# A change to a kernel

A Trainium2 kernel in raw Bass. Each change is traced through the code before it is run; then its result is given, and at the end why.

## The inputs

From the reference program:

~~~python
D_MODEL = 1024
BATCH = 1
SEQ = 256
DEPTH = 4
DEC_BATCH = 8
DEC_SEQ = 8
PAST_LEN = 2048
PAGE_SIZE = 128
N_MIXERS = 3
N_SGU_LAYERS = (DEPTH + 2) // 3
N_RET_LAYERS = (DEPTH + 1) // 3
N_GLA_LAYERS = DEPTH // 3
SGU_CHUNK = 128
SGU_WIDTH = D_MODEL
SGU_GROUPS = 4
RET_HEADS = 4
RET_DK = D_MODEL // RET_HEADS
RET_DV = 2 * D_MODEL // RET_HEADS
RET_CHUNK = 128
ROPE_BASE = 10000.0
GLA_HEADS = 4
GLA_DK = D_MODEL // 2 // GLA_HEADS
GLA_DV = D_MODEL // GLA_HEADS
GLA_GATE_RANK = 16
GLA_TAU = 16.0
GLA_CHUNK = 64
PEER_HEADS = 8
PEER_NKEYS = 128
PEER_EXPERTS = PEER_NKEYS * PEER_NKEYS
PEER_QDIM = 256
PEER_TOPK = 16
PEER_BLOCK = 256
DN_ALPHA = (2.0 * DEPTH) ** 0.25
DN_BETA = (8.0 * DEPTH) ** -0.25
LN_EPS = 1e-5
kernel_name = 'hybrid_sgu_retnet_gla_peer_step'
F32 = jnp.float32
~~~

The reference program's inputs, by name, type and shape:

~~~text
x_prompt: float32 [1, 256, 1024]
x_sample: float32 [8, 8, 1024]
state_ret: float32 [1, 8, 4, 256, 512]
state_gla: float32 [1, 8, 4, 128, 256]
sgu_w_in: float32 [2, 1024, 2048]
sgu_b_in: float32 [2, 2048]
sgu_v_g: float32 [2, 1024]
sgu_v_b: float32 [2, 1024]
sgu_w_s: float32 [2, 4, 128, 128]
sgu_b_s: float32 [2, 4, 128]
sgu_w_out: float32 [2, 1024, 1024]
ret_w_in: float32 [1, 1024, 6144]
ret_gn_g: float32 [1, 2048]
ret_w_out: float32 [1, 2048, 1024]
gla_w_in: float32 [1, 1024, 3088]
gla_w_a2: float32 [1, 16, 512]
gla_b_a: float32 [1, 512]
gla_rms_g: float32 [1, 256]
gla_w_out: float32 [1, 1024, 1024]
peer_w_q: float32 [4, 1024, 2048]
peer_keys_a: float32 [4, 128, 128]
peer_keys_b: float32 [4, 128, 128]
peer_u: float32 [4, 16384, 1024]
peer_v: float32 [4, 16384, 1024]
ln_g: float32 [4, 2, 1024]
ln_b: float32 [4, 2, 1024]
~~~

## The kernel

This version passes the check below. Parts that the changes do not touch are left out, as marked.

~~~python
from collections import namedtuple
from contextlib import ExitStack, contextmanager
import numpy as np
import concourse.bass as bass
from concourse import mybir
F32 = mybir.dt.float32
F16 = mybir.dt.float16
U32 = mybir.dt.uint32
ALU = mybir.AluOpType
ACT = mybir.ActivationFunctionType
AX = mybir.AxisListType.X
D = 1024
KT = D // 128
PROMPT, NB, LS = 256, 8, 8
SAMPLE = NB * LS
T = PROMPT + SAMPLE
ROWS = [128, 128, SAMPLE]
TILES = [(0, 128), (128, 128), (256, SAMPLE)]
DEPTH = 4
PAST = 2048
H = 4
EPS = 1e-5
ALPHA = (2.0 * DEPTH) ** 0.25
GROUP = 512
# ... lines 25 to 30 stand in the diff
LOWEST = -3.0e38
Job = namedtuple("Job", "col kind dest func bias scale width")
def ret_log_decay():
    return np.log1p(-np.exp2(-5.0 - np.arange(H))).astype(np.float32)
def shape_constants():
    f = np.float32
    def exp(x):
        return np.exp(x.astype(np.float64)).astype(f)
    pos = np.concatenate([np.arange(PROMPT), np.tile(PAST + np.arange(LS), NB)]).astype(f)
    inv = (10000.0 ** (-np.arange(0, 256, 2) / 256)).astype(f)
    ang = (pos[None, :] * inv[:, None]).astype(f)
    lg = ret_log_decay()
    step = np.concatenate([np.arange(128), np.arange(128), np.tile(np.arange(LS), NB)]).astype(f)
    size = np.concatenate([np.full(PROMPT, 128), np.full(SAMPLE, LS)]).astype(f)
    cross = exp((step + 1)[None, :] * lg[:, None])
    keep = exp((size - 1 - step)[None, :] * lg[:, None]) / f(16)
    rel = np.arange(128)[None, :] - np.arange(128)[:, None]
    decay = np.where(rel >= 0, exp(np.maximum(rel, 0).astype(f)[None] * lg[:, None, None]) / f(16), 0).astype(f)
# ... lines 49 to 62 left out
    rows = np.ones((128, 1), f)
    return {
        "c_cos": np.cos(ang.astype(np.float64)).astype(f),
        "c_sin": np.sin(ang.astype(np.float64)).astype(f),
        "c_cross": (rows[:, None] * cross[None]).astype(f),
# ... lines 68 to 72 left out
        "c_memcol": (rows[:, None] * member.T[None]).astype(f),
        "c_levels": np.ascontiguousarray(np.stack(levels).astype(f).transpose(1, 0, 2)),
        "c_start": (rows * start[None]).astype(f),
        "c_dec": (rows[:, None] * dec[None]).astype(f),
        "c_ident": np.eye(128, dtype=f),
        "c_iota": (rows * np.arange(NK)[None]).astype(f),
        "c_ones": np.ones((1, 128), f),
    }
def build(nc, io, out):
# ... lines 82 to 88 left out
    def linker(eng, sem):
        n = [0]
        def link(ins):
            n[0] += 1
            ins.then_inc(sem, 1)
            eng.wait_ge(sem, n[0])
# ... lines 95 to 98 left out
    ps = root.enter_context(nc.psum_tensor("ps", [128, 8, 512], F32))
# ... lines 100 to 121 left out
    def emit_transpose_copies(act, s, banks):
        n = 0
        for i, (t0, r) in enumerate(TILES):
            for q in range(KT // 4):
                act.wait_ge(s.tp, n + 1)
                nc.scalar.copy(x_T[:, 4 * q:4 * q + 4, t0:t0 + r],
# ... lines 128 to 130 left out
    def emit_high_parts(act, s):
        act.wait_ge(s.tp_used, 3 * KT // 4)
        for q in range(KT // 4):
            nc.scalar.copy(x_hi[:, 4 * q:4 * q + 4, :], x_T[:, 4 * q:4 * q + 4, :]).then_inc(s.hi, 1)
    def emit_low_parts(dve, s):
        for q in range(KT // 4):
            dve.wait_ge(s.hi, q + 1)
            nc.vector.tensor_tensor(x_lo[:, 4 * q:4 * q + 4, :], x_T[:, 4 * q:4 * q + 4, :],
                                    x_hi[:, 4 * q:4 * q + 4, :], ALU.subtract)
# ... lines 140 to 161 left out
    def project_in(w, jobs):
# ... lines 163 to 168 left out
        with ExitStack() as ctx, phase("w0", "w1", "w_hi", "w_lo", "out", "out_used") as (block, s):
# ... lines 170 to 183 left out
            def _(pe):
                for n, (g, j, f) in enumerate(units):
# ... lines 186 to 191 left out
                    parts = ((w_hi, x_hi), (w_hi, x_lo), (w_lo, x_hi))
                    if j.kind == "feature":
                        m = min(128, j.width - 128 * f)
                        for k in range(KT):
                            for e, (ww, xx) in enumerate(parts):
# ... lines 197 to 199 left out
                    else:
                        t0, r = TILES[f]
                        for k in range(KT):
                            for e, (ww, xx) in enumerate(parts):
# ... lines 204 to 211 left out
            def _(act):
                def split(g):
# ... lines 214 to 217 left out
                    for k in range(0, KT, KT // 2):
                        nc.scalar.activation(w_hi[:, g % 2, k:k + KT // 2, 0:j.width],
                                             w_in[:, g % 2, k:k + KT // 2, 0:j.width], ACT.Copy, scale=W_SCALE
                                             ).then_inc(s.w_hi, 1)
                split(0)
                for n, (g, j, f) in enumerate(units):
# ... lines 224 to 229 left out
                    nc.scalar.activation(dst, ps[0:dst.shape[0], n % 6, 0:width], j.func, bias=bias,
                                         scale=j.scale / W_SCALE).then_inc(s.out_used, 1)
            @block.vector
            def _(dve):
                for g, j in enumerate(jobs):
                    for k in range(0, KT, KT // 2):
                        dve.wait_ge(s.w_hi, 2 * g + k // (KT // 2) + 1)
                        at = (slice(None), g % 2, slice(k, k + KT // 2), slice(0, j.width))
                        nc.vector.scalar_tensor_tensor(out=w_lo[at], in0=w_in[at], scalar=W_SCALE, in1=w_hi[at],
                                                       op0=ALU.mult, op1=ALU.subtract).then_inc(s.w_lo, 1)
    def job(col, kind, dest, func=None, bias=None, scale=1.0, width=GROUP):
        return Job(col, kind, dest, func or ACT.Copy, bias, scale, width)
    def project_out(w, src, kt):
        with ExitStack() as ctx, phase("w0", "w1", "w2", "w3", "hi", "lo", "src_hi", "out") as (block, s):
# ... lines 244 to 250 left out
            def _(sp):
                for k in range(kt):
                    if k >= 4:
                        sp.wait_ge(s.lo, k - 3)
                    sp.dma_start(w_in[:, k % 4, :], w[128 * k:128 * k + 128, :]).then_inc(w_sem[k % 4], 16)
            @block.scalar
            def _(act):
                for k in range(kt):
                    nc.scalar.copy(s_hi[:, k, :], src[:, k, :]).then_inc(s.src_hi, 1)
# ... lines 260 to 262 left out
                    nc.scalar.activation(w_hi[:, k % 4, :], w_in[:, k % 4, :], ACT.Copy, scale=W_SCALE
                                         ).then_inc(s.hi, 1)
            @block.vector
            def _(dve):
                for k in range(kt):
                    dve.wait_ge(s.src_hi, k + 1)
                    nc.vector.tensor_tensor(s_lo[:, k, :], src[:, k, :], s_hi[:, k, :], ALU.subtract)
                    dve.wait_ge(s.hi, k + 1)
                    nc.vector.scalar_tensor_tensor(out=w_lo[:, k % 4, :], in0=w_in[:, k % 4, :], scalar=W_SCALE,
                                                   in1=w_hi[:, k % 4, :], op0=ALU.mult, op1=ALU.subtract
                                                   ).then_inc(s.lo, 1)
            @block.tensor
            def _(pe):
                for k in range(kt):
                    pe.wait_ge(s.lo, k + 1)
# ... lines 278 to 285 left out
    def residual_norm(layer, which):
        with ExitStack() as ctx, phase("loaded", "step", "var", "std", "affine", "gain", "ready",
# ... lines 288 to 301 left out
            def _(dve):
                link = linker(dve, s.step)
# ... lines 304 to 312 left out
                for i, (t0, r) in enumerate(TILES):
# ... lines 314 to 317 left out
                    link(nc.vector.tensor_scalar(x, x, mv[0:r, i, 0:1], rs[0:r, i:i + 1], ALU.subtract, ALU.mult))
# ... lines 319 to 339 left out
    def sgu(j, layer):
        w_in, w_out = io["sgu_w_in"][j], io["sgu_w_out"][j]
        with ExitStack() as ctx:
# ... lines 343 to 380 left out
            jobs = [job(GROUP * g, "feature", lambda f, g=g: u_T[:, 4 * g + f, :], ACT.Gelu_apprx_tanh,
                        b_col[:, 4 * g:4 * g + 4]) for g in range(2)]
            jobs += [job(D + GROUP * g, "token", lambda i, g=g: v[0:ROWS[i], i, GROUP * g:GROUP * g + GROUP],
                         ACT.Gelu_apprx_tanh, b_row[:, D + GROUP * g:D + GROUP * g + GROUP]) for g in range(2)]
            project_in(w_in, jobs)
            with phase("step", "var", "std", "gain", "ready", "mix", "mix_used", "stored") as (block, s):
# ... lines 387 to 391 left out
                def _(dve):
                    link = linker(dve, s.step)
# ... lines 394 to 398 left out
                    for i, (t0, r) in enumerate(TILES):
# ... lines 400 to 403 left out
                        link(nc.vector.tensor_scalar(row, row, mv[0:r, i, 0:1], rs[0:r, i:i + 1],
                                                     ALU.subtract, ALU.mult))
# ... lines 406 to 442 left out
    def recurrent(kd, width, chunks, att, qc, qm, kp, km, dec, v, gate_T, gain, centre, state_in, state_out_p,
# ... lines 444 to 452 left out
        with ExitStack() as ctx, phase("in0", "in1", "in2", "o0", "o1", "o2", "p_out", "kv", "state",
                                       "heads", "step", "var", "std", "norm", "tp", "tp_used") as (block, s):
# ... lines 455 to 489 left out
            def _(pe):
# ... lines 491 to 505 left out
                for h in range(H):
# ... lines 507 to 509 left out
                    for i in range(2):
# ... lines 511 to 514 left out
                        for c in mine:
                            lo, hi = chunks[c][1:]
# ... lines 517 to 522 left out
                            for k in range(kd):
                                update((h, "p", c, k), kp[lo:hi, i, h, 128 * k:128 * k + 128], v[lo:hi, i, ve])
# ... lines 525 to 539 left out
            def _(dve):
                link = linker(dve, s.step)
                for h in range(H):
# ... lines 543 to 582 left out
                    for i, (t0, r) in enumerate(TILES):
                        dve.wait_ge(s.std, 3 * h + i + 1)
                        link(nc.vector.reciprocal(rs[0:r, h, i:i + 1], sd[0:r, h, i:i + 1]))
                        if centre:
                            ins = nc.vector.tensor_scalar(o_n[0:r, i, :], ps[0:r, i, 0:width], mv[0:r, h, i, 0:1],
                                                          rs[0:r, h, i:i + 1], ALU.subtract, ALU.mult)
# ... lines 589 to 605 left out
    def retention(j, layer):
        with ExitStack() as cg:
            g_T = sb("g_T", [128, 16, T], ctx=cg)
            with ExitStack() as ctx:
# ... lines 610 to 627 left out
                with ExitStack() as cq:
                    with phase("loaded", "step", "pstep", "q_rot", "k_rot", "sc", "sc_used", "kt", "kt_used", "qs"
# ... lines 630 to 648 left out
                        def rotate(tt, link, a, tmp):
# ... lines 650 to 656 left out
                            tt(a0, a0, tmp[:, 0], ALU.subtract)
                            return tt(a1, a1, tmp[:, 1], ALU.add)
                        @block.vector
                        def _(dve):
                            link = linker(dve, s.step)
# ... lines 662 to 731 left out
    def gla(j, layer):
        with ExitStack() as cg:
            g_T = sb("g_T", [128, 8, T], ctx=cg)
            with ExitStack() as ctx:
# ... lines 736 to 743 left out
                with ExitStack() as cq:
# ... lines 745 to 747 left out
                    jobs = [job(0, "feature", lambda f: q_T[:, f, :], scale=128 ** -0.5),
# ... lines 749 to 755 left out
                    with phase("loaded", "step", "z", "z_sb", "az", "ez", "l1", "cum", "dif", "mag", "ex", "lev", "sc",
# ... lines 757 to 804 left out
                        def _(act):
# ... lines 806 to 812 left out
                            nc.scalar.activation(ex[:], az[:], ACT.Exp, scale=-1.0).then_inc(s.ez, 1)
                            act.wait_ge(s.ez, 1)
                            nc.scalar.activation(dif[:], ex[:], ACT.Ln, bias=1.0).then_inc(s.l1, 1)
                            for lv in range(1, LEVELS):
# ... lines 817 to 821 left out
                                nc.scalar.activation(ex[:], dif[:], ACT.Exp, scale=-1.0 / 16).then_inc(s.ex, 1)
                            act.wait_ge(s.dif, LEVELS)
                            act.wait_ge(s.lev, LEVELS)
                            nc.scalar.activation(ex[:], dif[:], ACT.Exp, scale=-1.0 / 16).then_inc(s.ex, 1)
                            act.wait_ge(s.kdec, 1)
                            nc.scalar.activation(dif[:], cum[:], ACT.Exp, scale=1.0 / 16).then_inc(s.ex, 1)
                            nc.scalar.activation(dec[:], last_b[:], ACT.Exp, scale=1.0 / 16)
# ... lines 829 to 832 left out
                        def _(dve):
                            link = linker(dve, s.step)
# ... lines 835 to 838 left out
                            link(nc.vector.tensor_tensor(z[:], z[:], dif[:], ALU.subtract))
# ... lines 840 to 846 left out
                            def spread(b):
# ... lines 848 to 851 left out
                                return nc.vector.tensor_tensor(o, a, mid, ALU.subtract)
# ... lines 853 to 881 left out
                            for c in range(4):
                                cc = slice(64 * c, 64 * c + 64)
                                nc.vector.tensor_tensor(dif[:, :, cc], cum[:, :, cc],
                                                        cum[:, :, 64 * c + 63:64 * c + 64].to_broadcast([128, H, 64]),
                                                        ALU.subtract)
                            for h in range(H):
                                a = cum[:, h, PROMPT:T].rearrange("p (n c) -> p n c", c=LS)
                                ins = nc.vector.tensor_tensor(dif[:, h, PROMPT:T].rearrange("p (n c) -> p n c", c=LS), a,
                                                              a[:, :, LS - 1:LS].to_broadcast([128, NB, LS]),
                                                              ALU.subtract)
# ... lines 892 to 918 left out
    def peer(layer):
        with ExitStack() as ctx:
# ... lines 921 to 925 left out
            u_in = sb("u_in", [128, 2, KT, 128], ctx=ctx)
            u_hi = sb("u_hi", [128, 2, KT, 128], F16, ctx=ctx)
            u_lo = sb("u_lo", [128, 2, KT, 128], F16, ctx=ctx)
            first = sb("first", [128, QUARTER, T], ctx=ctx)
            peer_choose(layer, ea_T, eb_T, gh_T, gl_T, iota, u_in, u_hi, u_lo, first)
            peer_experts(layer, ea_T, eb_T, gh_T, gl_T, iota, u_in, u_hi, u_lo, first)
        with ExitStack() as ctx:
            y_T = sb("y_T", [128, KT, T], ctx=ctx)
            with phase("moved", "x") as (block, s):
                @block.scalar
                def _(act):
                    scale = W_SCALE / (V_SCALE * G_SCALE)
                    nc.scalar.activation(y_T[:, :, 0:PROMPT], ps[:, 0:4, :].rearrange("p a (b t) -> p (a b) t", b=2),
                                         ACT.Copy, scale=scale)
                    nc.scalar.activation(y_T[:, :, PROMPT:T], ps[:, 4, :].rearrange("p (b t) -> p b t", b=KT),
                                         ACT.Copy, scale=scale)
            with phase("x") as (block, s):
                @block.tensor
                def _(pe):
                    for i, (t0, r) in enumerate(TILES):
                        for f in range(KT):
                            nc.tensor.transpose(ps[0:r, 2 * i + f // 4, 128 * (f % 4):128 * (f % 4) + 128],
                                                y_T[:, f, t0:t0 + r], ident[:])
# ... lines 949 to 955 stand in the diff
                                       "ready", "tp", "tp_used", "hi") as (block, s):
            w_in = sb("w_in", [128, 2, KT, QW], ctx=ctx)
            w_hi = sb("w_hi", [128, 2, KT, QW], F16, ctx=ctx)
            w_lo = sb("w_lo", [128, 2, KT, QW], F16, ctx=ctx)
            q_T = sb("q_T", [128, 2 * PH, T], ctx=ctx)
            keys = sb("keys", [128, 2, NK], ctx=ctx)
            sc = sb("sc", [128, SLOTS, 4, NK], ctx=ctx)
            sc2 = sb("sc2", [128, 4, NK], ctx=ctx)
            val = sb("val", [128, 2, 2, PK], ctx=ctx)
            idx = sb("idx", [128, 2, 2, PK], U32, ctx=ctx)
            idf = sb("idf", [128, 2, 2, PK], F16, ctx=ctx)
            cand = sb("cand", [128, 2, PK, PK], ctx=ctx)
            cand2 = sb("cand2", [128, 2, PK, PK], ctx=ctx)
            hot = sb("hot", [128, 2, 2, PK, PK], F16, ctx=ctx)
            keys_no = sb("keys_no", [128, NK], ctx=ctx)
            best = sb("best", [128, 2, PK], ctx=ctx)
            ci = sb("ci", [128, 2, PK], U32, ctx=ctx)
            ij = sb("ij", [128, 2, 2, PK], U32, ctx=ctx)
# ... lines 974 to 979 left out
            w_sem, w_lo_sem, u_sem = (s.w0, s.w1), (s.w_lo0, s.w_lo1), (s.u0, s.u1)
            w_q, u_tab = io["peer_w_q"][layer], io["peer_uT"]
            Q_BANK, S_BANK, TURN, H_BANK = 0, 2, 4, 5
            def in_order(eng, blocks, heads=None, weights=None, closing=None):
                for g, (lo, hi) in enumerate(RUNS):
                    if heads:
                        heads(g)
                    if lo == 0:
                        blocks(0)
                        lo = 1
                    if hi - 1 > lo:
                        with eng.Fori(lo, hi - 1) as n:
                            blocks(n * 2)
                    if closing and g == PH // 2 - 1:
                        closing()
                    blocks(2 * hi - 2)
                    if weights:
                        weights(g)
            def by_pool(hd):
                return hd % 2 == 1 and hd > 1
# ... lines 1000 to 1006 stand in the diff
                    if hd >= 2:
                        sp.wait_ge(w_lo_sem[hd % 2], hd // 2)
                    sp.dma_start(w_in[:, hd % 2], w_q[:, QW * hd:QW * hd + QW].rearrange("(k p) n -> p k n", p=128)
                                 ).then_inc(w_sem[hd % 2], 16)
                def load_u(c, p):
                    if not early(c):
                        sp.wait_ge(s.ul, c - 1)
                    sp.dma_start(u_in[:, p], u_tab[bass.ds(c + layer * NK, 1)].rearrange("o p k e -> p (o k) e")
                                 ).then_inc(u_sem[p], 16)
                load_w(0)
                load_w(1)
                for m, name in enumerate(("peer_keys_aT", "peer_keys_bT")):
                    sp.dma_start(keys[:, m, :], io[name][layer]).then_inc(s.loaded, 16)
                sp.dma_start(keys_no[:], io["c_iota"]).then_inc(s.loaded, 16)
                load_u(0, 0)
                load_u(1, 1)
                load_w(2)
                load_w(3)
# ... lines 1025 to 1028 left out
                def blocks(c):
                    if not final(c):
                        load_u(c + 2, 0)
                        load_u(c + 3, 1)
                in_order(sp, blocks, weights=weights)
            @block.scalar
            def _(act):
                def split_w(hd):
                    p = hd % 2
                    act.wait_ge(w_sem[p], 16 * (hd // 2 + 1))
                    if by_pool(hd):
                        nc.scalar.activation(w_in[:, p], w_in[:, p], ACT.Copy, scale=W_SCALE).then_inc(s.w_sc, 1)
# ... lines 1041 to 1043 left out
                    nc.scalar.activation(w_hi[:, p], w_in[:, p], ACT.Copy, scale=1.0 if by_pool(hd) else W_SCALE
                                         ).then_inc(s.w_hi, 1)
                def scale_u(c, p):
                    act.wait_ge(u_sem[p], (c - p) * 8 + 16)
                    nc.scalar.activation(u_in[:, p], u_in[:, p], ACT.Copy, scale=U_SCALE).then_inc(s.us, 1)
                def high_u(c, p):
                    act.wait_ge(s.us, c + 1)
                    if not early(c):
                        act.wait_ge(s.h, c - 1)
                    nc.scalar.copy(u_hi[:, p], u_in[:, p]).then_inc(s.uh, 1)
# ... lines 1054 to 1067 left out
                def queries(hd):
                    for n in (2 * hd, 2 * hd + 1):
                        act.wait_ge(s.q, n + 1)
                        nc.scalar.activation(q_T[:, n, :], ps[:, Q_BANK + n % 2, 0:T], ACT.Copy,
                                             scale=1.0 / W_SCALE).then_inc(s.q_used, 1)
                def blocks(c):
                    for p in range(2):
                        if not final(c):
                            scale_u(c + p + 2, p)
                            high_u(c + p + 2, p)
                        act.wait_ge(s.h, c + p + 1)
                        nc.scalar.activation(first[:, bass.ds(c + p, 1), :].rearrange("p o t -> p (o t)"),
                                             ps[:, H_BANK + p, 0:T], ACT.Gelu_apprx_tanh, scale=1.0 / U_SCALE
                                             ).then_inc(s.gelu, 1)
                def scores(g):
                    for i, (t0, r) in enumerate(TILES):
# ... lines 1084 to 1087 left out
                        nc.scalar.copy(sc[0:r, m % SLOTS], ps[0:r, S_BANK + m % 2, :].rearrange("p (e n) -> p e n", e=4)
# ... lines 1089 to 1093 left out
                in_order(act, blocks, heads, closing=exponentials)
                for i, (t0, r) in enumerate(TILES):
                    act.wait_ge(s.tp, i + 1)
                    for m in range(3):
                        nc.scalar.copy(dsts[m][:, t0:t0 + r], ps[:, TURN, 128 * m:128 * m + r]).then_inc(s.tp_used, 1)
                act.wait_ge(s.tp_used, 9)
                nc.scalar.copy(gh_T[:], gt_T[:]).then_inc(s.hi, 1)
            @block.gpsimd
            def _(pool):
                def low_w(hd):
                    pool.wait_ge(s.w_hi, hd + 1)
                    nc.gpsimd.tensor_tensor(w_lo[:, 1], w_in[:, 1], w_hi[:, 1], ALU.subtract).then_inc(s.w_lo1, 1)
                def low_u(c, p):
                    pool.wait_ge(s.uh, c + 1)
                    nc.gpsimd.tensor_tensor(u_lo[:, p], u_in[:, p], u_hi[:, p], ALU.subtract).then_inc(s.ul, 1)
# ... lines 1109 to 1113 left out
                def blocks(c):
                    if not final(c):
                        low_u(c + 2, 0)
                        low_u(c + 3, 1)
                in_order(pool, blocks, weights=weights)
            @block.tensor
            def _(pe):
# ... lines 1121 to 1137 left out
                def blocks(c):
                    for p in range(2):
                        pe.wait_ge(s.uh, c + p + 1)
                        pe.wait_ge(s.ul, c + p + 1)
                        if not early(c):
                            pe.wait_ge(s.gelu, c + p - 1)
                        for k in range(KT):
                            dst = ps[:, H_BANK + p, 0:T]
                            nc.tensor.matmul(dst, u_hi[:, p, k, :], x_hi[:, k, :], start=(k == 0), stop=False)
                            nc.tensor.matmul(dst, u_hi[:, p, k, :], x_lo[:, k, :], start=False, stop=False)
                            last = nc.tensor.matmul(dst, u_lo[:, p, k, :], x_hi[:, k, :], start=False,
                                                    stop=(k == KT - 1))
                        last.then_inc(s.h, 1)
# ... lines 1151 to 1163 left out
                in_order(pe, blocks, heads)
# ... lines 1165 to 1173 left out
            def _(dve):
                link = linker(dve, s.step)
# ... lines 1176 to 1192 left out
                def choose(g, i):
# ... lines 1194 to 1208 left out
                    nc.vector.tensor_tensor(pick[0:r, i, 2, heads], best[0:r],
                                            best[0:r, :, 0:1].to_broadcast([r, 2, PK]), ALU.subtract
                                            ).then_inc(s.shift, 1)
                    rows = [r, 4 * PK, PK]
                    link(nc.vector.tensor_tensor(
                        hot[0:r].rearrange("p m h a b -> p (m h a) b"),
                        ijf[0:r].rearrange("p m h (k o) -> p (m h k) o", o=1).to_broadcast(rows),
                        iota[0:r, 0:PK, 0].rearrange("p (o k) -> p o k", o=1).to_broadcast(rows), ALU.is_equal))
# ... lines 1217 to 1221 left out
                def low_w(hd):
                    p = hd % 2
                    dve.wait_ge(s.w_hi, hd + 1)
                    nc.vector.scalar_tensor_tensor(out=w_lo[:, p], in0=w_in[:, p], scalar=W_SCALE, in1=w_hi[:, p],
                                                   op0=ALU.mult, op1=ALU.subtract).then_inc(w_lo_sem[p], 1)
                low_w(0)
                low_w(1)
                dve.wait_ge(s.loaded, 48)
                link(nc.vector.tensor_copy(iota[:], keys_no[:].rearrange("p (k o) -> p k o", o=1)
                                           .to_broadcast([128, NK, 2])))
                for g in range(PH // 2):
                    for i in range(3):
                        choose(g, i)
                        if i == 0 and 2 * g + 2 < PH:
                            low_w(2 * g + 2)
                for i, (t0, r) in enumerate(TILES):
                    dve.wait_ge(s.exp, i + 1)
                    link(nc.vector.tensor_reduce(tot[0:r, i], pick[0:r, i, 2], AX, ALU.add))
                    link(nc.vector.reciprocal(inv[0:r, i], tot[0:r, i]))
                    nc.vector.scalar_tensor_tensor(out=pick[0:r, i, 2], in0=pick[0:r, i, 2], scalar=G_SCALE,
                                                   in1=inv[0:r, i].rearrange("p (h o) -> p h o", o=1)
                                                   .to_broadcast([r, PH, PK]), op0=ALU.mult, op1=ALU.mult
                                                   ).then_inc(s.ready, 1)
                dve.wait_ge(s.hi, 1)
                nc.vector.tensor_tensor(gl_T[:], gt_T[:], gh_T[:], ALU.subtract)
# ... lines 1247 to 1253 stand in the diff
            v_lo = sb("v_lo", [128, 2, D], F16, ctx=ctx)
            ge = sb("ge", [128, 2, T], ctx=ctx)
            w = sb("w", [128, 2, T], ctx=ctx)
            w_hi = sb("w_hi", [128, 2, T], F16, ctx=ctx)
            w_lo = sb("w_lo", [128, 2, T], F16, ctx=ctx)
            hot_b = sb("hot_b", [128, 2, GT // 2, NK, 2], F16, ctx=ctx)
            hot = sb("hot", [128, 2, GT // 2, QUARTER, 2], F16, ctx=ctx)
            hot_hi = sb("hot_hi", [128, 2, GT // 2, QUARTER, 2], F16, ctx=ctx)
            hot_lo = sb("hot_lo", [128, 2, GT // 2, QUARTER, 2], F16, ctx=ctx)
            u_sem, v_sem = (s.u0, s.u1), (s.v0, s.v1)
            H_BANK, G_BANK = 5, 7
            def number(q, c):
                return c + QUARTER * q
# ... lines 1267 to 1277 stand in the diff
                return iota[:, k0:k0 + width].rearrange("p (o k) e -> p o k e", o=1).to_broadcast(
                    [128, GT // 2, width, 2])
            def scatter_vector(dve, q, c, p):
# ... lines 1281 to 1289 stand in the diff
                                        ).then_inc(s.rows, 1)
# ... lines 1291 to 1296 stand in the diff
            def scatter_tensor(pe, q, c, p):
                n = number(q, c)
                pe.wait_ge(s.rows, n + 1)
                pe.wait_ge(s.cols, n + 1)
                if not (q == 0 and isinstance(c, int) and c < 1):
                    pe.wait_ge(s.g_used, n)
                for e in range(GT):
                    dst = ps[:, G_BANK, QUARTER * e:QUARTER * e + QUARTER]
                    rows = hot_b[:, p, e // 2, :, e % 2]
                    nc.tensor.matmul(dst, rows, hot_hi[:, p, e // 2, :, e % 2], start=True, stop=False)
                    last = nc.tensor.matmul(dst, rows, hot_lo[:, p, e // 2, :, e % 2], start=False, stop=True)
                last.then_inc(s.g, 1)
            def scatter_scalar(act, q, c, p):
                n = number(q, c)
                act.wait_ge(s.g, n + 1)
                if q >= 2:
                    act.wait_ge(s.w, QUARTER * (q - 1))
                nc.scalar.copy(gates[:, q % 2, :, bass.ds(c * GT, GT)],
                               ps[:, G_BANK, 0:GT * QUARTER].rearrange("p (t a) -> p a t", a=QUARTER)
                               ).then_inc(s.g_used, 1)
            def load_u(sp, q, c, p):
                if u_later(q, c):
                    sp.wait_ge(s.ul, u_number(q, c) - 1)
                sp.dma_start(u_in[:, p], u_tab[bass.ds(c + (layer * NK + QUARTER * q), 1)]
                             .rearrange("o p k e -> p (o k) e")).then_inc(u_sem[p], 16)
            def load_v(sp, q, c, p):
                if later(q, c):
                    sp.wait_ge(s.vl, number(q, c) - 1)
                sp.dma_start(v_in[:, p], v_tab[bass.ds(c + (layer * NK + QUARTER * q), 1)]
                             .rearrange("o e d -> e (o d)")).then_inc(v_sem[p], 16)
            def u_high(act, q, c, p):
                act.wait_ge(u_sem[p], (u_number(q, c) - p) * 8 + 16)
# ... lines 1329 to 1334 stand in the diff
                    act.wait_ge(s.y, number(q, c) - 1)
                nc.scalar.activation(v_hi[:, p], v_in[:, p], ACT.Copy, scale=V_SCALE).then_inc(s.vh, 1)
            def u_low(dve, q, c, p):
                dve.wait_ge(s.uh, u_number(q, c) + 1)
                nc.vector.scalar_tensor_tensor(out=u_lo[:, p].rearrange("p k e -> p (k e)"),
                                               in0=u_in[:, p].rearrange("p k e -> p (k e)"), scalar=U_SCALE,
                                               in1=u_hi[:, p].rearrange("p k e -> p (k e)"), op0=ALU.mult,
                                               op1=ALU.subtract).then_inc(s.ul, 1)
            def v_low(dve, q, c, p):
                dve.wait_ge(s.vh, number(q, c) + 1)
                nc.vector.scalar_tensor_tensor(out=v_lo[:, p], in0=v_in[:, p], scalar=V_SCALE, in1=v_hi[:, p],
                                               op0=ALU.mult, op1=ALU.subtract).then_inc(s.vl, 1)
            def gelu(act, q, c, p):
                if q > 0:
                    n = number(q, c)
                    act.wait_ge(s.h, u_number(q, c) + 1)
                    if u_later(q, c):
                        act.wait_ge(s.w, n - 1)
                    nc.scalar.activation(ge[:, p], ps[:, H_BANK + p, 0:T], ACT.Gelu_apprx_tanh, scale=1.0 / U_SCALE
                                         ).then_inc(s.gelu, 1)
            def w_high(act, q, c, p):
                n = number(q, c)
                act.wait_ge(s.w, n + 1)
                if later(q, c):
                    act.wait_ge(s.y, n - 1)
                nc.scalar.copy(w_hi[:, p], w[:, p]).then_inc(s.wh, 1)
            def gate(dve, q, c, p):
# ... lines 1362 to 1367 stand in the diff
                src = ge[:, p] if q > 0 else first[:, bass.ds(c, 1), :].rearrange("p o t -> p (o t)")
                nc.vector.tensor_tensor(w[:, p], src,
                                        gates[:, q % 2, bass.ds(c, 1), :].rearrange("p o t -> p (o t)"), ALU.mult
                                        ).then_inc(s.w, 1)
            def w_low(pool, q, c, p):
                pool.wait_ge(s.wh, number(q, c) + 1)
                nc.gpsimd.tensor_tensor(w_lo[:, p], w[:, p], w_hi[:, p], ALU.subtract).then_inc(s.wl, 1)
            def product_u(pe, q, c, p):
                n = u_number(q, c)
                pe.wait_ge(s.uh, n + 1)
                pe.wait_ge(s.ul, n + 1)
                if u_later(q, c):
                    pe.wait_ge(s.gelu, n - 1)
                for k in range(KT):
                    dst = ps[:, H_BANK + p, 0:T]
                    nc.tensor.matmul(dst, u_hi[:, p, k, :], x_hi[:, k, :], start=(k == 0), stop=False)
                    nc.tensor.matmul(dst, u_hi[:, p, k, :], x_lo[:, k, :], start=False, stop=False)
                    last = nc.tensor.matmul(dst, u_lo[:, p, k, :], x_hi[:, k, :], start=False, stop=(k == KT - 1))
                last.then_inc(s.h, 1)
            def product_v(pe, q, c, p):
                n = number(q, c)
                begin = isinstance(n, int) and n == 0
                end = isinstance(n, int) and n == NK - 1
# ... lines 1391 to 1393 left out
                    for m, (vv, ww) in enumerate(((v_hi, w_hi), (v_hi, w_lo), (v_lo, w_hi))):
                        lhs = vv[:, p, 128 * f:128 * f + 128]
                        nc.tensor.matmul(ps[:, f // 2, 256 * (f % 2):256 * (f % 2) + 256], lhs, ww[:, p, 0:PROMPT],
                                         start=(begin and m == 0 and f % 2 == 0), stop=(end and m == 2),
                                         skip_group_check=True)
                        last = nc.tensor.matmul(ps[:, 4, SAMPLE * f:SAMPLE * f + SAMPLE], lhs, ww[:, p, PROMPT:T],
                                                start=(begin and m == 0 and f == 0), stop=(end and m == 2),
                                                skip_group_check=True)
                last.then_inc(s.y, 1)
            def pairs(eng, q, head, tail, pair):
                if head:
                    pair(q, 0)
                with eng.Fori(1 if head else 0, QUARTER // 2 - (1 if tail else 0)) as n:
                    pair(q, n * 2)
                if tail:
                    pair(q, QUARTER - 2)
            def each_pair(eng, pair, begin=None):
                for q in range(4):
# ... lines 1412 to 1417 stand in the diff
                at_end = isinstance(c, int) and c + p + by >= QUARTER
# ... lines 1419 to 1424 stand in the diff
                            load_u(sp, q, c + p, p)
                        load_v(sp, q, c + p, p)
                each_pair(sp, pair)
# ... lines 1428 to 1437 stand in the diff
                        if w_next(c, p):
                            gelu(act, q, c + p + 1, 1 - p)
                        if u_ahead(q, c, p, 2):
                            u_high(act, *block_at(q, c + p + 2), p)
                        if not (done and p):
                            v_high(act, q, c + p + 1, 1 - p)
                        if w_next(c, p):
                            w_high(act, q, c + p + 1, 1 - p)
                        if q < 3:
                            scatter_scalar(act, q + 1, c + p, p)
                def begin(q):
                    gelu(act, q, 0, 0)
                    w_high(act, q, 0, 0)
# ... lines 1451 to 1460 stand in the diff
                    for p in range(2):
                        if q < 3:
                            scatter_vector(dve, q + 1, c + p, p)
                        if w_next(c, p):
                            gate(dve, q, c + p + 1, 1 - p)
                        if u_ahead(q, c, p, 2):
                            u_low(dve, *block_at(q, c + p + 2), p)
                        if not (done and p):
                            v_low(dve, q, c + p + 1, 1 - p)
# ... lines 1470 to 1479 stand in the diff
                            scatter_pool(pool, q + 1, c + p, p)
                        if w_next(c, p):
                            w_low(pool, q, c + p + 1, 1 - p)
# ... lines 1483 to 1492 stand in the diff
                            product_u(pe, *block_at(q, c + p + 1), 1 - p)
                        if q < 3:
                            scatter_tensor(pe, q + 1, c + p, p)
                        product_v(pe, q, c + p, p)
                each_pair(pe, pair)
    with root:
        yield_layers = (sgu, retention, gla)
        for layer in range(DEPTH):
            yield_layers[layer % 3](layer // 3, layer)
            peer(layer)
        with phase("stored") as (block, s):
            @block.sync
            def _(sp):
                sp.dma_start(out[0].rearrange("b (i p) d -> p (b i) d", p=128), x_tok[:, 0:2, :]
                             ).then_inc(s.stored, 16)
                sp.dma_start(out[1].rearrange("b l d -> (b l) d"), x_tok[0:SAMPLE, 2, :]).then_inc(s.stored, 16)
                sp.wait_ge(s.stored, 32)
_PLAIN = ["x_prompt", "x_sample", "state_ret", "state_gla", "sgu_w_in", "sgu_b_in", "sgu_v_g", "sgu_v_b", "sgu_b_s",
# ... lines 1511 to 1536 left out
~~~

## The check

Each version is built for the chip and then run in the instruction-level simulator with its race detector on. The run must end, and the outputs must be finite and agree with the reference within bounds. A version can fail by a data race, a semaphore race, a deadlock, NaN or inf, wrong values, a read of memory that it has not written, or a refusal by the build. The simulator fills memory that was never written with NaN and refuses most reads of bytes that still belong to an earlier tile.

## Change 1, to the kernel above

~~~diff
--- before.py
+++ after.py
@@ -25,6 +25,7 @@
 LEVELS = 7
 PH, PK, NK = 8, 16, 128
 QUARTER = NK // 4
+UNDER = 28
 GT = T // QUARTER
 U_SCALE, V_SCALE, G_SCALE = 64.0, 16.0, 16.0
 W_SCALE = 64.0
@@ -949,7 +950,7 @@
         residual_norm(layer, 1)
     def peer_choose(layer, ea_T, eb_T, gh_T, gl_T, iota, u_in, u_hi, u_lo, first):
         QW = 2 * NK
-        RUNS = ((0, 2), (2, 5), (5, 8), (8, QUARTER // 2))
+        RUNS = ((0, 2), (2, 5), (5, 8), (8, UNDER // 2))
         SLOTS = 6
         with ExitStack() as ctx, phase("loaded", "w0", "w1", "w_sc", "w_hi", "w_lo0", "w_lo1", "q", "q_used", "u0", "u1", "us",
                                        "uh", "ul", "h", "gelu", "sc", "sc_sb", "free", "step", "picked", "shift", "exp",
@@ -1000,7 +1001,7 @@
             def early(c):
                 return isinstance(c, int) and c < 2
             def final(c):
-                return isinstance(c, int) and c == QUARTER - 2
+                return isinstance(c, int) and c == UNDER - 2
             @block.sync
             def _(sp):
                 def load_w(hd):
@@ -1247,7 +1248,7 @@
     def peer_experts(layer, ea_T, eb_T, gh_T, gl_T, iota, u_in, u_hi, u_lo, first):
         u_tab, v_tab = io["peer_uT"], io["peer_v"]
         with ExitStack() as ctx, phase("u0", "u1", "v0", "v1", "uh", "ul", "vh", "vl", "h", "gelu", "w", "wh", "wl",
-                                       "y", "eq", "rows", "cols", "g", "g_used") as (block, s):
+                                       "y", "eq", "rows", "cols", "g", "g_used", "us") as (block, s):
             gates = sb("gates", [128, 2, QUARTER, T], ctx=ctx)
             v_in = sb("v_in", [128, 2, D], ctx=ctx)
             v_hi = sb("v_hi", [128, 2, D], F16, ctx=ctx)
@@ -1267,11 +1268,11 @@
             def later(q, c):
                 return not (q == 0 and isinstance(c, int) and c < 2)
             def u_number(q, c):
-                return number(q, c) - QUARTER
+                return number(q, c) - UNDER
             def block_at(q, c):
                 return (q + 1, c - QUARTER) if isinstance(c, int) and c >= QUARTER else (q, c)
             def u_later(q, c):
-                return not (q == 1 and isinstance(c, int) and c < 2)
+                return not (q == 0 and u_number(q, c) < 2)
             def spread(x, width, t):
                 return x[:, t].rearrange("p (t o e) -> p t o e", o=1, e=2).to_broadcast([128, GT // 2, width, 2])
             def numbers(k0, width):
@@ -1281,9 +1282,11 @@
                 n = number(q, c)
                 t = bass.ds(c * GT, GT)
                 if later(q, c):
-                    dve.wait_ge(s.g, n - 1)
+                    dve.wait_ge(s.cols, n - 1)
                 nc.vector.tensor_tensor(hot[:, p], numbers(QUARTER * q, QUARTER), spread(ea_T, QUARTER, t),
                                         ALU.is_equal).then_inc(s.eq, 1)
+                if later(q, c):
+                    dve.wait_ge(s.g, n - 1)
                 nc.vector.tensor_tensor(hot_b[:, p], numbers(0, NK), spread(eb_T, NK, t), ALU.is_equal)
                 dve.wait_ge(s.eq, n + 1)
                 nc.vector.tensor_tensor(hot_hi[:, p], hot[:, p], spread(gh_T, QUARTER, t), ALU.mult
@@ -1291,6 +1294,8 @@
             def scatter_pool(pool, q, c, p):
                 n = number(q, c)
                 t = bass.ds(c * GT, GT)
+                if later(q, c):
+                    pool.wait_ge(s.g, n - 1)
                 pool.wait_ge(s.eq, n + 1)
                 nc.gpsimd.tensor_tensor(hot_lo[:, p], hot[:, p], spread(gl_T, QUARTER, t), ALU.mult
                                         ).then_inc(s.cols, 1)
@@ -1329,6 +1334,21 @@
                 if u_later(q, c):
                     act.wait_ge(s.h, u_number(q, c) - 1)
                 nc.scalar.activation(u_hi[:, p], u_in[:, p], ACT.Copy, scale=U_SCALE).then_inc(s.uh, 1)
+            def u_opening_scalar(act, c, p):
+                n = u_number(0, c)
+                act.wait_ge(u_sem[p], (n - p) * 8 + 16)
+                nc.scalar.activation(u_in[:, p], u_in[:, p], ACT.Copy, scale=U_SCALE).then_inc(s.us, 1)
+                act.wait_ge(s.us, n + 1)
+                if n >= 2:
+                    act.wait_ge(s.h, n - 1)
+                nc.scalar.copy(u_hi[:, p], u_in[:, p]).then_inc(s.uh, 1)
+            def gelu_opening(act, c, p):
+                act.wait_ge(s.h, u_number(0, c) + 1)
+                nc.scalar.activation(first[:, c, :], ps[:, H_BANK + p, 0:T], ACT.Gelu_apprx_tanh, scale=1.0 / U_SCALE
+                                     ).then_inc(s.gelu, 1)
+            def u_opening_pool(pool, c, p):
+                pool.wait_ge(s.uh, u_number(0, c) + 1)
+                nc.gpsimd.tensor_tensor(u_lo[:, p], u_in[:, p], u_hi[:, p], ALU.subtract).then_inc(s.ul, 1)
             def v_high(act, q, c, p):
                 act.wait_ge(v_sem[p], (number(q, c) - p) * 8 + 16)
                 if later(q, c):
@@ -1362,6 +1382,8 @@
                 n = number(q, c)
                 if q > 0:
                     dve.wait_ge(s.gelu, u_number(q, c) + 1)
+                elif isinstance(c, int) and c == 0:
+                    dve.wait_ge(s.gelu, QUARTER - UNDER)
                 dve.wait_ge(s.g_used, QUARTER * (q + 1))
                 if later(q, c):
                     dve.wait_ge(s.wl, n - 1)
@@ -1412,6 +1434,19 @@
                     if begin:
                         begin(q)
                     pairs(eng, q, q <= 1, True, pair)
+            def opening(eng, step, blocks=None):
+                starts = range(UNDER, QUARTER, 2)
+                parts = len(starts) + 1
+                bounds = [(QUARTER // 2) * i // parts for i in range(parts + 1)]
+                for i in range(parts):
+                    if i and blocks:
+                        blocks(starts[i - 1])
+                    lo = bounds[i]
+                    if i == 0:
+                        step(0)
+                        lo = 1
+                    with eng.Fori(lo, bounds[i + 1]) as n:
+                        step(n * 2)
             def w_next(c, p):
                 return not (isinstance(c, int) and c + p == QUARTER - 1)
             def u_ahead(q, c, p, by):
@@ -1419,6 +1454,8 @@
                 return at_end if q == 0 else not (q == 3 and at_end)
             @block.sync
             def _(sp):
+                for c in range(UNDER, QUARTER):
+                    load_u(sp, 0, c, c % 2)
                 def pair(q, c):
                     for p in range(2):
                         if q > 0:
@@ -1428,10 +1465,17 @@
             @block.scalar
             def _(act):
                 v_high(act, 0, 0, 0)
-                def opening(q, c):
+                def step(c):
                     scatter_scalar(act, 0, c, 0)
                     scatter_scalar(act, 0, c + 1, 1)
-                pairs(act, 0, True, False, opening)
+                def blocks(c):
+                    for p in range(2):
+                        if c + p + 2 < QUARTER:
+                            u_opening_scalar(act, c + p + 2, p)
+                        gelu_opening(act, c + p, p)
+                u_opening_scalar(act, UNDER, 0)
+                u_opening_scalar(act, UNDER + 1, 1)
+                opening(act, step, blocks)
                 def pair(q, c):
                     done = q == 3 and isinstance(c, int) and c == QUARTER - 2
                     for p in range(2):
@@ -1451,10 +1495,10 @@
                 each_pair(act, pair, begin)
             @block.vector
             def _(dve):
-                def opening(q, c):
+                def step(c):
                     scatter_vector(dve, 0, c, 0)
                     scatter_vector(dve, 0, c + 1, 1)
-                pairs(dve, 0, True, False, opening)
+                opening(dve, step)
                 v_low(dve, 0, 0, 0)
                 def pair(q, c):
                     done = q == 3 and isinstance(c, int) and c == QUARTER - 2
@@ -1470,10 +1514,13 @@
                 each_pair(dve, pair, lambda q: gate(dve, q, 0, 0))
             @block.gpsimd
             def _(pool):
-                def opening(q, c):
+                def step(c):
                     scatter_pool(pool, 0, c, 0)
                     scatter_pool(pool, 0, c + 1, 1)
-                pairs(pool, 0, True, False, opening)
+                def blocks(c):
+                    for p in range(2):
+                        u_opening_pool(pool, c + p, p)
+                opening(pool, step, blocks)
                 def pair(q, c):
                     for p in range(2):
                         if q < 3:
@@ -1483,10 +1530,13 @@
                 each_pair(pool, pair, lambda q: w_low(pool, q, 0, 0))
             @block.tensor
             def _(pe):
-                def opening(q, c):
+                def step(c):
                     scatter_tensor(pe, 0, c, 0)
                     scatter_tensor(pe, 0, c + 1, 1)
-                pairs(pe, 0, True, False, opening)
+                def blocks(c):
+                    product_u(pe, 0, c, 0)
+                    product_u(pe, 0, c + 1, 1)
+                opening(pe, step, blocks)
                 def pair(q, c):
                     for p in range(2):
                         if u_ahead(q, c, p, 1):
~~~

### Trace

**Step 1. The hunks, in order.**
- `UNDER = 28` is a new constant beside `QUARTER = 32`.
- `RUNS` ends at `UNDER // 2 = 14`, and `final(c)` tests `c == 26`, in `peer_choose`.
- `peer_experts` gains the semaphore `us`.
- `u_number` subtracts 28. `u_later` tests `q == 0 and u_number(q, c) < 2`.
- `scatter_vector` waits on `cols` before `hot` and on `g` before `hot_b`. `scatter_pool` gains its own wait on `g`.
- New helpers `u_opening_scalar`, `gelu_opening` and `u_opening_pool` touch `u_in`, `u_hi`, `u_lo`, `first`, and banks 5 and 6.
- `gate` at q=0, c=0 waits for `gelu >= 4`.
- `opening` interleaves scatter steps with blocks 28 to 31.
- SP: a loop of `load_u` for c = 28..31 stands before `each_pair`.
- ACT, DVE, Pool, PE: `pairs(..., opening)` becomes `opening(...)`.

**Step 2. `peer_choose` with 28 blocks.** The last run is (8, 14). `in_order` runs `Fori(8, 13)`, so c goes from 16 to 24; then `closing()` at g=3; then `blocks(26)`. There `final(26)` is true, so nothing beyond block 27 is loaded: c=24 loads 26 and 27. ACT, Pool and SP call `in_order` with the same bounds, so their counts agree. `first[:, 0..27]` is written here, and rows 28..31 are left to the next phase. The waits in the omitted lines of this function cannot be judged.

**Step 3. Bounds of `opening`.** `starts = 28, 30`, `parts = 3`, `bounds = [0, 5, 10, 16]`. Trip 0 does `step(0)` and then `Fori(1, 5)`, c = 2..8. Trip 1 does `blocks(28)` and then `Fori(5, 10)`, c = 10..18. Trip 2 does `blocks(30)` and then `Fori(10, 16)`, c = 20..30. All sixteen steps occur once, in order, on each engine that scatters. `blocks` is called with plain integers, so `n >= 2` in `u_opening_scalar` is a Python comparison. `u_later` compares `u_number` only at q=0, and the printed q=0 calls pass integers.

**Step 4. Scatter waits.** At n=2, p=0, DVE rewrites `hot[:, 0]`. Its other-engine reader at n=0 is Pool's `hot_lo` product, whose completion makes `cols` 1, and the wait is `cols >= n - 1 = 1`. `hot_b` and `hot_hi` were read by PE at n=0, and `g >= 1` covers both. Pool's `hot_lo` write waits for `g >= 1` as well. At n=31 the waits are 30 for slot 1, last used at n=29, which is count 30. The split wait keeps every reader covered.

**Step 5. SP's new loop, value by value.** The lines are `for c in range(UNDER, QUARTER): load_u(sp, 0, c, c % 2)`, and inside, `if u_later(q, c): sp.wait_ge(s.ul, u_number(q, c) - 1)`.
- c=28: `u_number` 0, no wait, `u_in[:, 0]`, u0 to 16.
- c=29: `u_number` 1, no wait, `u_in[:, 1]`, u1 to 16.
- c=30: `u_number` 2, so SP waits for `ul >= 1`.
- c=31: `u_number` 3, so SP waits for `ul >= 2`.

The waits are the right ones for the slots: `u_opening_pool` is the last reader of the slot's old contents. But SP now stops in its stream at c=30 until Pool has finished block 28. What stands behind it? `each_pair(sp, pair)`, whose `pair` holds `load_v(sp, q, c + p, p)`. So no `load_v` is issued until `ul` has reached 2.

**Step 6. Who raises `ul` to 1?** In this phase `ul` is raised by `u_opening_pool` and `u_low`. Pool's stream is `step(0)`, `Fori(1, 5)`, then `u_opening_pool(pool, 28, 0)`, which waits on `pool.wait_ge(s.uh, u_number(0, c) + 1)`, that is `uh >= 1`. `u_low` on DVE also waits on `uh`, and comes much later. So a first `uh` is needed, and `uh` is raised only by `u_opening_scalar` and `u_high`, both on ACT.

**Step 7. ACT's stream from its start.** The unchanged first line is `v_high(act, 0, 0, 0)`. The new calls `u_opening_scalar(act, UNDER, 0)` and `u_opening_scalar(act, UNDER + 1, 1)` follow it, and `opening(act, step, blocks)` follows those. `v_high` begins with `act.wait_ge(v_sem[p], (number(q, c) - p) * 8 + 16)`, which at q=0, c=0, p=0 is `v0 >= 16`. The only increment of `v0` is `.then_inc(v_sem[p], 16)` in `load_v`, from SP.

Could that load be issued earlier than step 5 has it? The SP block is printed: the loop, the definition of `pair`, then `each_pair(sp, pair)`. `each_pair` takes no `begin` for SP. There is no `load_v` above the loop, and no other engine issues one.

The ring is therefore:
- ACT waits for `v0 >= 16`, which needs SP's `load_v(0, 0, 0)`.
- SP is stopped before it, at c=30, on `ul >= 1`.
- `ul` needs Pool's block 28, which waits for `uh >= 1`.
- `uh` needs ACT's `u_opening_scalar(28)`, which is behind `v_high`.

A wait stands in each engine's own instruction stream, and the Trainium skill's overview page says each engine has its own program counter and meets the others only through semaphores. Nothing lets ACT pass its wait or SP pass its own. In the old code SP went straight to `load_v` at q=0, since `if q > 0` kept `load_u` out of that pair, so ACT's first wait was met.

**Step 8. Does anything else stop first or go wrong earlier?** PE's scatter 0 completes with `g = 1`. ACT never reaches `scatter_scalar`, so `g_used` stays 0; PE's scatter at n=1 waits for `g_used >= 1` and stops. DVE and Pool stop shortly after on `cols` or `g`. Every engine ends blocked, with no wrong access on the way: the two loads in flight write `u_in` slots whose readers belonged to the earlier phase.

**Step 9. The remaining semaphores, briefly.** Were the ring absent, would `ul`, shared by Pool and DVE, be ordered? DVE's first raise at n=4 follows `uh >= 5`. In ACT's order that comes after `gelu_opening(31)`, which waits for `h >= 4`, and PE's fourth product had waited for `ul >= 4`. So Pool's raises precede it. `u_sem` at n=2 waits for (2-0)*8+16 = 32, two loads. At n=4 `load_u(1, 0)` waits for `ul >= 3`, the release of n=2. `gate` at c=0 waits for `gelu >= 4`, the four opening blocks. The `first[:, c, :]` destination is an SBUF row of T values and legal for ACT. Pool's subtraction has only SBUF operands.

**Step 10. Weighing.** The counts, slots and bounds agree. One fault stands, and it does not depend on timing: ACT's first wait in `peer_experts` needs a DMA that SP will issue only after ACT has gone further. It should be met in the first layer's `peer_experts`, before any value there is finished. The forecast is a hang among ACT, SP and Pool.

Verdict before the run: it deadlocks (chance of passing: 3 in 100).

### Result

The version deadlocked.

~~~text
DeadlockException: Deadlock detected!
simulate(): machine quiescent with 47 timeline(s) still parked — deadlock:
  core 0 I-3587: parked on SemWait { wait: SyncWait { sync_type: semaphore, id: 105, ant_name: Some("ul_3554"), wait_mode: sem_ge_imm, wait_value: Some(1), wait_reg: None }, receive_overhead_ns: 0 }
  core 0 I-3761: parked on SemWait { wait: SyncWait { sync_type: semaphore, id: 102, ant_name: Some("v0_3551"), wait_mode: sem_ge_imm, wait_value: Some(16), wait_reg: None }, receive_overhead_ns: 8 }
  core 0 I-4355: parked on SemWait { wait: SyncWait { sync_type: semaphore, id: 117, ant_name: Some("g_3566"), wait_mode: sem_ge_reg, wait_value: None, wait_reg: Some("DVE_tmp_4322") }, receive_overhead_ns: 11 }
  core 0 I-4963: parked on SemWait { wait: SyncWait { sync_type: semaphore, id: 117, ant_name: Some("g_3566"), wait_mode: sem_ge_reg, wait_value: None, wait_reg: Some("Pool_tmp_4946") }, receive_overhead_ns: 8 }
[cut]
~~~

## Trying a fix

Step 7 of the trace found this ring. The message shows its two printed ends: I-3587 waits for `ul_3554` at 1, SP's load at c=30, and I-3761 waits for `v0_3551` at 16, ACT's leading `v_high`. The register waits on `g_3566` follow; the list is cut.

~~~diff
--- before.py
+++ after.py
@@ -1465,5 +1465,4 @@
             @block.scalar
             def _(act):
-                v_high(act, 0, 0, 0)
                 def step(c):
                     scatter_scalar(act, 0, c, 0)
@@ -1477,4 +1476,5 @@
                 u_opening_scalar(act, UNDER + 1, 1)
                 opening(act, step, blocks)
+                v_high(act, 0, 0, 0)
                 def pair(q, c):
                     done = q == 3 and isinstance(c, int) and c == QUARTER - 2
~~~

ACT now raises `uh` for blocks 28 and 29 and serves every scatter before it needs `v0 >= 16`. Pool can then raise `ul` to 2, SP passes both stops and issues `load_v`, and DVE's `v_low` still comes after its own opening. Counts and tiles are unchanged. The risk is a race or wrong value that the deadlock hid, in the shortened `peer_choose`, its left-out lines, or the handover at q=1; the printed counts show none. Chance of passing: 88 in 100.

The patched version passed the check.

The run confirms that the ring is gone and shows no race or wrong value behind it; the patched version was not run on a chip. The patch cures the fault. It gives up splitting the first `v` block ahead of the opening. The forecast's "every scatter" holds for q=0 alone: `scatter_scalar(act, q + 1, c + p, p)` comes later. The pass also settles, for the check, the left-out lines that the forecast named as a risk.

## Why change 1 failed

The deciding rule is this: a wait holds back everything behind it in its engine's stream. The earlier kernel had the same `v_high` first, but SP reached `load_v` without a wait on ACT. The overview page's independent streams joined by semaphores mean a chip would hang too (not run).

The trace in hindsight. The forecast was right. Steps 5 to 7 decided it, and they hold: SP's wait at c=30, the raisers of `ul`, and ACT's `v_high` ahead of all of them. Step 8 left open whether DVE and Pool stop "on `cols` or `g`"; the message shows `g` for both. Step 2 set aside waits of `peer_choose` in omitted lines; the patched version, which keeps that code, settles them for the check. The same pass agrees with step 9, which found the order of the raises of `ul` and the waits on `u_sem` sound apart from the ring.

To carry over. When a load that must wait for a slot is put ahead of other loads in the stream of the engine that issues them, list the loads now behind it, and check that no engine needs one of them before the work that frees the slot.
